# A change to a kernel

A Trainium2 kernel in raw Bass. Each change is traced through the code before it is run; then its result is given, and at the end why.

## The inputs

From the reference program:

~~~python
D_MODEL = 1024
BATCH = 1
SEQ = 256
DEPTH = 2
N_MEM = 256
EPS = 1e-6
A_WIDTH = 512
CONV_WIDTH = 3
POOL_WINDOWS = (2, 4, 8, 16)
POOL_GROUP = 128
B_WIDTH = 512
C_HEADS = 8
C_LATENT = 128
C_HEAD_DIM = 64
IDX_HEADS = 8
IDX_DIM = 64
DSA_TOPK_MAX = 256
Q_BLOCK = 128
REL_BUCKETS = 32
REL_MAX_DIST = 128
D_HEADS = 4
D_KEY = 128
D_VAL = 128
CHUNK = 64
X_HEADS = 4
X_HEAD_DIM = 256
N_KEYS = 128
N_EXPERTS = 16384
PEER_HEADS = 8
PEER_QDIM = 256
PEER_HALF = 128
PEER_TOPK = 16
PEER_BLOCK = 128
EVEN_SPLITS = (512, 512, 512, 512)
ODD_SPLITS = (1024, 128, 512, 64, 8, 512, 512, 512, 512)
EVEN_IN = 2048
ODD_IN = 3784
MIX_WIDTH = 1024
BLOCK = 128
MLA_HEADS = 8
MLA_Q_LORA = 256
MLA_KV_LORA = 128
MLA_NOPE = 64
MLA_ROPE = 32
MLA_V = 64
ROPE_BASE = 10000.0
DIL_HEADS = 8
DIL_HEAD_DIM = 64
DIL_PATTERNS = ((128, 1), (512, 4), (2048, 16))
SWA_Q_HEADS = 16
SWA_KV_HEADS = 2
SWA_HEAD_DIM = 64
SWA_WINDOW = 128
D_FF = -(-8 * D_MODEL // (3 * 256)) * 256
N_ODD = DEPTH // 2
def setup_inputs(seed=0):
    out = dict(first_inputs(seed))
    for name, value in second_inputs(seed + 1).items():
        if name != "x":
            out[name + "_2"] = value
    return out
def setup_inputs(seed=0):
    import zlib
    import numpy as np
    out = dict(_drawn_inputs(seed))
    spreads = {}
    factors = {'even_pool_scale': 2.901,
     'odd_kv_norm': 8.0,
     'odd_hg_norm': 6.684,
     'mem_norm': 5.988,
     'xattn_norm': 7.456,
     'peer_norm': 4.487,
     'e_q_norm_2': 7.498,
     'e_kv_norm_2': 4.002,
     'ffn_norm_2': 2.745,
     'o_sinks_2': 3.558}
    for name, (base, spread) in spreads.items():
        noise = np.random.default_rng([zlib.crc32(name.encode()), seed]).standard_normal(out[name].shape)
        drawn = base * np.exp(spread * noise) if base else spread * noise
        out[name] = __import__('jax').numpy.asarray(drawn.astype(out[name].dtype))
    for name, factor in factors.items():
        out[name] = (out[name] * factor).astype(out[name].dtype)
    return out
~~~

## The kernel

This version passes the check below. Parts that the changes do not touch are left out, as marked.

~~~python
from contextlib import ExitStack
import concourse.bass as bass
from concourse import mybir
import numpy as np
P = 128
T = 256
NT = T // P
D = 1024
DC = D // P
EPS = 1e-6
BLK = 1024
SLOTS = 2
# ... lines 13 to 17 left out
HIGH = 3.3e38
# ... lines 19 to 23 left out
D_FF = 2816
FC = D_FF // P
# ... lines 26 to 43 left out
NORMS = [("mix0", DC, "mix_norm", 0), ("mem", DC, "mem_norm", 0), ("x0", DC, "xattn_norm", 0),
         ("peer0", DC, "peer_norm", 0), ("mix1", DC, "mix_norm", 8), ("x1", DC, "xattn_norm", 8),
         ("peer1", DC, "peer_norm", 8), ("final", DC, "final_norm", 0), ("mix2", DC, "attn_norm_2", 0),
         ("ffn0", DC, "ffn_norm_2", 0), ("mix3", DC, "attn_norm_2", 8), ("ffn1", DC, "ffn_norm_2", 8),
         ("final2", DC, "final_norm_2", 0)]
NORM_NO = {n[0]: i for i, n in enumerate(NORMS)}
GATHERED = [n[0] for n in NORMS if n[0] not in ("mix0", "mem", "x0")]
GATHERS = DC - 2
ADDS = {"mix0": "even_out", "x0": "x0o", "peer0": None, "mix1": "odd_out", "x1": "x1o", "peer1": None,
        "mix2": "e_out", "ffn0": "ffn0d", "mix3": "o_out", "ffn1": "ffn1d"}
# ... lines 54 to 60 left out
POOLED = AHEAD + 3
# ... lines 62 to 71 stand in the diff
            for b in range(per):
                blocks.append(((name, m, b), (name, m)))
# ... lines 74 to 82 left out
        for tt in range(NT):
            for half in range(2):
                g((kind, "OT", tt, half), "both")
    def norm(name):
        g(("norm", name), "act")
# ... lines 88 to 109 left out
        for b, ms in enumerate(PEER_MS):
# ... lines 111 to 119 left out
        for tt in range(NT):
# ... lines 121 to 136 left out
        g(("pool", j), "both")
# ... lines 138 to 144 stand in the diff
            blocks.append((("odd_in", m, 0), ("odd_in", m)))
# ... lines 146 to 148 left out
                g(("level", lv, half), "dve")
# ... lines 150 to 158 stand in the diff
    odd_in(IK)
    for tt in range(NT):
# ... lines 161 to 200 left out
    for tt in range(NT):
# ... lines 202 to 213 left out
    for tt in range(NT):
# ... lines 215 to 232 left out
    for tt in range(NT):
# ... lines 234 to 241 left out
def build_stacks(nc, x, mem, vecs, cst, w_stream, iw_w, sinks, rel_bias, c_cnt, c_neg, c_masks, c_bucket,
                 c_rope, c_dil, c_swa, out):
    groups, blocks = plan_groups()
    NO = {key: n for n, (key, _) in enumerate(groups)}
    BNO = {key: n for n, (key, _) in enumerate(blocks)}
    reader = ["dve" if r == "both" else r for _, r in groups]
# ... lines 248 to 253 left out
    bank_of, before, holder, turn = [], [], {}, 0
    for n, (key, _) in enumerate(groups):
        turned = ("peer0turned", "peer1turned")
# ... lines 257 to 262 left out
    with ExitStack() as ctx:
        def sb(name, shape, dt=F32):
            return ctx.enter_context(nc.sbuf_tensor(name, shape, dt))
        def sem(name):
            return ctx.enter_context(nc.semaphore(name))
        def stage(*wanted):
            with ExitStack() as scope:
                held = [scope.enter_context(nc.sbuf_tensor(name, [P] + list(shape), dt)) for name, shape, dt in wanted]
                return [t[tuple([slice(None)] * (len(w[1]) + 1))] for t, w in zip(held, wanted)]
# ... lines 272 to 276 left out
        _, memH, memL = stage(("mem_before", [MEM0], F32), ("memH", [DC, T], F32R), ("memL", [DC, T], F32R))
        _, att_L, att_P, att_PT, att_O, att_OTH, att_OTL = stage(
            ("att_before", [ATT0], F32), ("att_L", [DEEP, 258], F32), ("att_P", [DEEP, 258], F32),
            ("att_PT", [DEEP, 256], F32), ("att_O", [2, 1024], F32), ("att_OTH", [8, 256], F32R),
            ("att_OTL", [8, 256], F32R))
# ... lines 282 to 290 left out
        _, rel_bucket, rel_rows = stage(("rel_before", [MEM0 - 1024], F32), ("rel_bucket", [512], F32),
                                        ("rel_rows", [512], F32))
        x_k, x_v, x_q = stage(("x_k", [8, 256], F32), ("x_v", [2, 1024], F32), ("x_q", [8, 256], F32))
        pr_qH, pr_qL, pr_s, pr_w, pr_v, pr_i, pr_if, pr_c, pr_cw, pr_eq, pr_m, x1_k, x1_v = stage(
            ("pr_qH", [16, 256], F32R), ("pr_qL", [16, 256], F32R), ("pr_s", [2, 16, 128], F32),
# ... lines 296 to 301 stand in the diff
            od_yH, od_yL, od_neg, od_rel, od_sc, hg_A, hg_f, hg_QL0, hg_QL1, hg_KL0, hg_KL1, hg_dq, hg_dk, \
            hg_dq1, hg_dk1, hg_mask, hg_S, hg_X = stage(
# ... lines 304 to 316 left out
        ml_cq, ml_ckv, ml_kr, ml_qB, ml_kB, ml_vB, ml_nH, ml_nL, ml_q, ml_k, ml_vA, ml_rope, ml_t, ml_neg, \
            ml_dil, ml_nf = stage(
                ("ml_cq", [2, 256], F32), ("ml_ckv", [256], F32), ("ml_kr", [2, 256], F32), ("ml_qB", [4, 256], F32),
                ("ml_kB", [4, 256], F32), ("ml_vB", [2, 512], F32),
                ("ml_nH", [3, 256], F32R), ("ml_nL", [3, 256], F32R), ("ml_q", [8, 256], F32),
# ... lines 322 to 331 stand in the diff
        act_in, wgtH, wgtL = stage(("act_in", [4, T], F32), ("wgtH", [2, T], F32R), ("wgtL", [2, T], F32R))
        sb("shared", [P, DC * T])
        hnH, hnL = sb("hnH", [P, DC, T], F32R), sb("hnL", [P, DC, T], F32R)
# ... lines 335 to 337 left out
        root_sb = act_out[:, 0, :]
# ... lines 339 to 344 left out
        small = sb("small", [P, 96])
        eps = small[:, 80:81]
# ... lines 347 to 350 left out
        relb_dram = nc.dram_tensor("relb_rows", [P, 8, 512], F32, kind="Internal").ap()
# ... lines 352 to 356 left out
        hn, memn, pr_q, wgt = (hnH, hnL), (memH, memL), (pr_qH, pr_qL), (wgtH, wgtL)
        ident, ones, iota = con[:, 0:128], con[:, 128:256], con[:, 256:384]
        def V(name, c):
            return vec[:, VOFF[name] + c:VOFF[name] + c + 1]
# ... lines 361 to 365 left out
        group_done = sem("group_done")
        read_by = {"act": sem("read_by_act"), "dve": sem("read_by_dve")}
# ... lines 368 to 371 left out
        values, highs = sem("values"), sem("highs")
        sq_done, hn_done, gathered = sem("sq_done"), sem("hn_done"), sem("squares_gathered")
# ... lines 374 to 384 left out
        act_parked = [sem(f"act_parked{i}") for i in range(2)]
        act_back = [sem(f"act_back{i}") for i in range(4)]
        act_sums, dve_sums = sem("act_sums"), sem("dve_sums")
        bucket_in, table_out, rows_out = [sem(n) for n in ("bucket_in", "rel_table_out", "relb_rows_out")]
        lb_max, lb_exp = sem("lb_max"), sem("lb_exp")
        hg_sig, hg_ln, hg_diff, hg_exp, hg_prod = [sem(n) for n in ("hg_sig", "hg_ln", "hg_diff", "hg_exp", "hg_prod")]
        ho_sq_s, silu_s, hg_y = sem("ho_squares"), sem("hg_silu"), sem("hg_y")
        ckv_sq_s, ckvn_s, rel_used = sem("ckv_sq"), sem("ckvn"), sem("rel_used")
# ... lines 393 to 398 stand in the diff
        def last_read(b):
# ... lines 400 to 407 left out
        def split_high(eng, b, i=0):
# ... lines 409 to 423 left out
        def split_low(eng, b, i=0):
# ... lines 425 to 432 left out
        def feed(eng, n):
            if id(eng) not in fed:
                return
            nxt, split, own = fed[id(eng)]
            while nxt < len(blocks) and (nxt < NBUF or last_read(nxt - NBUF) < n):
                if own(nxt):
# ... lines 439 to 450 stand in the diff
        for kind in ("x0", "dsa", "x1", "mla", "swa"):
# ... lines 452 to 456 left out
        X_SCALE = 256 ** -0.5
# ... lines 458 to 469 left out
        def probs_done(eng, kind, j):
            if kind in ("x0", "x1"):
                read_of(eng, (kind, "S", j))
            else:
                feed(eng, NO[(kind, "S", j)])
# ... lines 475 to 483 stand in the diff
            npairs = len(blocks) // 2
# ... lines 485 to 575 left out
        def _(pe):
            at = [0]
            stands = [0]
            def bank(key):
                n = NO[key]
                assert n == at[0], (key, n, at[0])
                at[0] += 1
                reused(n)
                return psum[bank_of[n]]
# ... lines 585 to 600 left out
            def norm(name, parts, ready, base):
                ps = bank(name)
                for c, part in enumerate(parts):
# ... lines 604 to 626 stand in the diff
                            first(k)
                        last = product(ps[0:width, 0:T], both(blk, FULL, slice(k * width, (k + 1) * width)),
# ... lines 629 to 644 stand in the diff
                for k in range(DC):
                    rhs = both(w(wkeys[k // per]), FULL, slice(k % per * cols, (k % per + 1) * cols))
                    for tt, ps in enumerate(held, first):
                        last = product(ps[:, 0:cols], both(src, FULL, k, slice(tt * P, (tt + 1) * P)), rhs,
                                       k == 0, k == DC - 1)
                        if k == DC - 1:
                            last.then_inc(group_done, 1)
# ... lines 652 to 710 left out
            def cross(l):
                x = f"x{l}"
# ... lines 713 to 721 stand in the diff
# ... lines 722 to 726 left out
# ... lines 727 to 735 stand in the diff
                            ps = bank((p + "s", tt, b, f))
# ... lines 737 to 741 left out
                            last.then_inc(group_done, 1)
# ... lines 743 to 814 left out
                for half in range(2):
                    for by in (act_sums, dve_sums):
                        pe.wait_ge(by, 2 * l + half + 1)
                    for c in range(4 * half, 4 * half + 4):
                        ps = bank((p + "turned", c))
                        for tt in range(NT):
                            last = pe.transpose(ps[:, tt * P:(tt + 1) * P], sums[:, tt, c * P:(c + 1) * P], ident)
# ... lines 822 to 831 stand in the diff
                            normed(f, k)
                        last = product(ps[:, 0:T], both(blk, FULL, slice(k * P, (k + 1) * P)), both(hn, FULL, k),
                                       k == 0, k == DC - 1)
                        if k == DC - 1:
                            last.then_inc(group_done, 1)
# ... lines 837 to 863 left out
            def level(*lvs):
                for lv in lvs:
# ... lines 866 to 869 left out
                    for half in range(2):
# ... lines 871 to 875 left out
                        last.then_inc(group_done, 1)
            def scores(tt):
                for hd in range(8):
                    r = slice(64 * (hd % 2), 64 * (hd % 2) + 64)
                    ps = bank(("is", tt, hd))
                    pe.matmul(ps[:, 0:T], od_iq[r, hd // 2, tt * P:(tt + 1) * P], od_ik[r, :],
# ... lines 882 to 891 stand in the diff
                last = pe.transpose(ps[:, s * P:(s + 1) * P], od_ckvn[:, s * P:(s + 1) * P], ident)
            last.then_inc(group_done, 1)
# ... lines 894 to 994 left out
# ... lines 995 to 1004 stand in the diff
                      lambda hd, s: sw_v[:, s, (hd // 8) * 64:(hd // 8 + 1) * 64])
# ... lines 1006 to 1011 left out
        def _(act):
# ... lines 1013 to 1018 left out
            def take(key):
                assert reader[NO[key]] == "act" and rank[NO[key]] == reads[0] + 1, key
                reads[0] += 1
                return filled(act, key)
            def root(key, n, dst=root_sb):
                if key[0] == "norm" and key[1] not in ("mem", "x0"):
                    assert rank[NO[key]] == reads[0] + 1, key
                    reads[0] += 1
                    act.wait_ge(group_done, NO[key] + 1)
                    ps = psum[bank_of[NO[key]]]
                else:
                    ps = take(key)
                act.activation(dst, ps[:, 0:T], ACT.Sqrt, bias=eps,
                               scale=1.0 / n).then_inc(read_by["act"], 1)
            def high(dst, src, key=None):
                if key:
                    read_of(act, key)
                else:
                    splits[0] += 1
                    act.wait_ge(values, splits[0])
                act.activation(dst, src, ACT.Copy).then_inc(highs, 1)
            def high_of(key, dst, scale=1.0, src=lambda ps: ps[:, 0:T]):
                ps = filled(act, key)
                act.activation(dst, src(ps), ACT.Copy, scale=scale).then_inc(bank_high, 1)
            def squares(name):
# ... lines 1044 to 1050 stand in the diff
                        act.wait_ge(x_in, 16)
# ... lines 1052 to 1065 stand in the diff
                            feed(act, NO[("norm", name)] + 1)
            def copy(key, dst, rows=P, cols=T, scale=1.0):
                ps = take(key)
                act.activation(dst, ps[0:rows, 0:cols], ACT.Copy, scale=scale).then_inc(read_by["act"], 1)
            def attention(kind):
# ... lines 1071 to 1107 left out
                for tt in range(NT):
                    for half in range(2):
                        high_of((kind, "OT", tt, half), att_OTH[:, half * 4:half * 4 + 4, tt * P:(tt + 1) * P],
                                src=lambda ps: ps[:, :].rearrange("p (a b) -> p a b", a=4))
            def cross(l):
                x = f"x{l}"
                if l == 0:
                    for m in range(8):
                        copy((x + "k", m), x_k[:, m, :])
                    squares(x)
# ... lines 1118 to 1134 stand in the diff
                                 pr_s[:, tt, 8 * b + 4 * f:8 * b + 4 * f + 4, :].rearrange("p a b -> p (a b)"), cols=512)
# ... lines 1136 to 1217 left out
                        split_high(act, b0 + N_KEYS + 3 + c)
# ... lines 1219 to 1224 stand in the diff
                                   ACT.Copy).then_inc(act_sums, 1)
            def ffn(l):
# ... lines 1227 to 1239 stand in the diff
            act.activation(lbv[:, 8:16], lbv[:, 0:8], ACT.Exp).then_inc(lb_exp, 1)
            act.wait_ge(zero_done, 2)
            ps = take(("relb",))
            act.activation(rel_rows[0:8], ps[0:8, :], ACT.Copy).then_inc(read_by["act"], 1)
            for m in range(16):
                dst = ev_pv[:, m, 16:272] if m < 4 else (ev_u, ev_c, ev_b)[(m - 4) % 3][:, (m - 4) // 3, :]
# ... lines 1246 to 1259 left out
            def odd_in(*ms):
                for m in ms:
                    copy(("odd_in", m), od[m])
# ... lines 1263 to 1269 left out
            def scores(tt):
                for hd in range(8):
                    ps = take(("is", tt, hd))
                    i = tt * 8 + hd
                    if i >= 2:
# ... lines 1275 to 1291 stand in the diff
            odd_in(IQ[1], IQ[2])
# ... lines 1293 to 1349 left out
            for tt in range(NT):
                copy(("va", tt), ml_vA[:, tt, :], cols=512)
# ... lines 1352 to 1361 stand in the diff
            assert reads[0] == seen["act"]
        @block.vector
        def _(dve):
            links, reads, splits = [0], [0], [0]
            fed[id(dve)] = [0, split_low, lambda b: not any(b in r for r in pools)]
            def link(ins):
# ... lines 1368 to 1377 stand in the diff
            def low(dst, src, part):
                splits[0] += 1
                dve.wait_ge(highs, splits[0])
                return dve.tensor_tensor(dst, src, part.bitcast(F32), ALU.subtract)
            def low_of(key, dst, part, src=lambda ps: ps[:, 0:T]):
# ... lines 1383 to 1388 stand in the diff
                dst = h if name == "final" else sq
                H, L = (memH, memL) if name == "mem" else hn
                whole = name in ("final", "final2")
# ... lines 1392 to 1402 stand in the diff
                        if name == "final":
                            gather("mix2", c - 1)
                    if c and not whole:
                        low(L[:, c - 1, :], sq[:, c - 1, :], H[:, c - 1, :]).then_inc(hn_done, 1)
            def gather(name, c):
                if name in GATHERED and 0 < c < DC - 1:
                    done = GATHERS * GATHERED.index(name) + c - 1
                    dve.wait_ge(sq_done, DC * NORM_NO[name] + c + 1)
                    dve.wait_ge(gathered, done)
                    dve.tensor_tensor(sq[:, 0, :], sq[:, 0, :], sq[:, c, :], ALU.add).then_inc(gathered, 1)
            def add(name, nxt):
                for m in range(DC):
# ... lines 1415 to 1420 stand in the diff
                hv = ATT_V[kind]
                for i in range(len(items) + ATT_LAG_O):
                    if i < len(items):
# ... lines 1424 to 1427 left out
                        scale = att_scale(kind, hd)
# ... lines 1429 to 1433 left out
                        else:
                            ps = take((kind, "S", i))
                            L = att_L[:, i % DEEP, :]
# ... lines 1437 to 1464 left out
            def peer(l):
# ... lines 1466 to 1468 left out
                def top16(vals, idx, src, work, n):
# ... lines 1470 to 1478 left out
                    link(last)
# ... lines 1480 to 1487 stand in the diff
                            tt, hp = q // 2, slice(4 * (q % 2), 4 * (q % 2) + 4)
# ... lines 1489 to 1574 left out
                for half in range(2):
# ... lines 1576 to 1601 stand in the diff
                add(f, "final2" if l else "mix3")
# ... lines 1603 to 1644 left out
            for j in range(4):
                ps = take(("pool", j))
                dve.wait_ge(bank_high, both_no[("pool", j)] + 1)
                dve.scalar_tensor_tensor(ycatL[:, 4 + j, :], ps[:, 0:T], V("even_pool_scale", j),
                                         ycatH[:, 4 + j, :].bitcast(F32), ALU.mult,
                                         ALU.subtract).then_inc(read_by["dve"], 1)
            add("mix0", "x0")
# ... lines 1652 to 1660 stand in the diff
                last = dve.tensor_scalar(hg_f[:, hd * T:(hd + 1) * T], hg_f[:, hd * T:(hd + 1) * T],
# ... lines 1662 to 1666 left out
            dve.wait_ge(hg_ln, 1)
# ... lines 1668 to 1673 stand in the diff
# ... lines 1674 to 1800 left out
            for hd in range(8):
                for s in range(2):
                    ps = take(("uq", hd, s))
                    dve.tensor_tensor(ml_t[r, s, :], ps[r, 0:T], ml_rope[r, s, :], ALU.mult).then_inc(read_by["dve"], 1)
                dve.wait_ge(read_by["dve"], reads[0])
# ... lines 1806 to 1808 left out
# ... lines 1809 to 1814 stand in the diff
            add("mix3", "ffn1")
# ... lines 1816 to 1854 left out
    def cut(wt, cols, width=P):
# ... lines 1856 to 1872 left out
    groups, blocks = plan_groups()
    out = np.zeros((len(blocks), P, BLK), np.float32)
    for n, (key, _) in enumerate(blocks):
# ... lines 1876 to 1882 left out
        elif name in ("x0k", "x1k"):
            b = chunk(a["xattn_wkv"][int(name[1])], m)
        elif name in ("x0v", "x1v"):
            wv = a["xattn_wkv"][int(name[1])][:, D + m * 512:D + (m + 1) * 512]
            b = cut(wv[key[2] * 256:(key[2] + 1) * 256], slice(None))
        elif name in ("x0q", "x1q"):
            b = chunk(a["xattn_wq"][int(name[1])], m)
        elif name in ("x0o", "x1o"):
            b = chunk(a["xattn_wo"][int(name[1])], m)
        elif name in ("peer0q", "peer1q"):
            b = chunk(a["peer_wq"][int(name[4])], m)
        elif name in ("peer0key", "peer1key"):
            keys = a["peer_keys"][int(name[4])].reshape(16, P, P)[8 * m:8 * m + 8]
            b = keys.transpose(2, 0, 1).reshape(P, -1)
        elif name in ("peer0u", "peer1u"):
            u = a["peer_u"][int(name[4])][m * P:(m + 1) * P]
            b = u.reshape(P, DC, P).transpose(2, 1, 0).reshape(P, -1)
        elif name in ("peer0v", "peer1v"):
# ... lines 1901 to 1931 left out
        elif name in ("ffn0gu", "ffn1gu"):
            b = chunk(a["f_w_gate_up_2"][int(name[3])], key[2] * FC + m)
        elif name in ("ffn0d", "ffn1d"):
# ... lines 1935 to 1977 left out
~~~

## The check

Each version is built for the chip and then run in the instruction-level simulator with its race detector on. The run must end, and the outputs must be finite and agree with the reference within bounds. A version can fail by a data race, a semaphore race, a deadlock, NaN or inf, wrong values, a read of memory that it has not written, or a refusal by the build. The simulator fills memory that was never written with NaN and refuses most reads of bytes that still belong to an earlier tile.

## Change 1, to the kernel above

~~~diff
--- before.py
+++ after.py
@@ -62,10 +62,17 @@
 LEAD = 3
 PEER_MS = range(9), range(9, 16)
 CKV, IK, IQ, HQ, HF, HG = 8, 9, range(10, 14), range(14, 18), range(18, 22), range(22, 26)
+RAW = {"peer0": [("peer0q", m) for m in range(LEAD)], "peer1": [("peer1q", m) for m in range(LEAD)],
+       "mix1": [("odd_in", m) for m in (CKV, *HF)], "x1": [("x1q", m) for m in range(8)],
+       "mix3": [("swa_in", m) for m in range(9)],
+       "ffn0": [("ffn0gu", m, s) for m in range(FC) for s in range(2)],
+       "ffn1": [("ffn1gu", m, s) for m in range(FC) for s in range(2)]}
+RAW_KEYS = {key for keys in RAW.values() for key in keys}
+REWRITTEN = ["peer0", "mix1", "peer1"]
 def plan_groups():
     groups, blocks = [], []
     def g(key, reader):
-        groups.append((key, reader))
+        groups.append((key, "dve" if key in RAW_KEYS else reader))
     def lin(name, n, reader, per=1):
         for m in range(n):
             g((name, m), reader)
@@ -138,7 +145,6 @@
     lin("even_out", 8, "dve")
     cross(0)
     peer(0)
-    norm("mix1")
     def odd_in(*ms):
         for m in ms:
             g(("odd_in", m), "act")
@@ -150,9 +156,11 @@
     def scores(tt):
         for h in range(8):
             g(("is", tt, h), "act")
-    odd_in(CKV, *HF)
+    odd_in(CKV, *HF[0:2])
+    norm("mix1")
+    odd_in(*HF[2:4], *HQ[0:2])
     g(("ckv_sq",), "act")
-    odd_in(*HQ)
+    odd_in(*HQ[2:4])
     g(("ckvT",), "act")
     odd_in(*IQ)
     levels(1)
@@ -296,6 +304,7 @@
             ("pr_w", [16, 128], F32), ("pr_v", [2, 16, 16], F32), ("pr_i", [2, 16, 16], F32),
             ("pr_if", [2, 16, 16], F32), ("pr_c", [8, 256], F32), ("pr_cw", [8, 256], F32), ("pr_eq", [2048], F32),
             ("pr_m", [14, 8, 16], F32), ("x1_k", [2, 256], F32), ("x1_v", [2, 512], F32))
+        pr_raw = pr_eq[:, 0:LEAD * T].rearrange("p (a b) -> p a b", a=LEAD)
         pr_tv, pr_px, pr_pa, pr_pb, pr_paf, pr_pbf = [pr_m[:, k] for k in range(6)]
         pr_e, pr_g, pr_i1, pr_i2 = [[pr_m[:, 6 + 2 * k], pr_m[:, 7 + 2 * k]] for k in range(4)]
         od_q, od_ckv, od_ik, od_iq, od_hq, od_hf, od_hg, od_hi, od_ckvn, od_ckvT, od_iw, od_sel, od_relb, \
@@ -322,10 +331,12 @@
                 ("ml_k", [8, 256], F32), ("ml_vA", [2, 512], F32), ("ml_rope", [2, 256], F32),
                 ("ml_t", [2, 256], F32), ("ml_neg", [2, 256], F32), ("ml_dil", [16, 256], F32),
                 ("ml_nf", [3, 256], F32))
-        sw_q, sw_k, sw_v, sw_bias = stage(("sw_q", [8, 256], F32), ("sw_k", [256], F32), ("sw_v", [2, 128], F32),
-                                          ("sw_bias", [32, 256], F32))
-        ff_s, ff_f, ff_aH, ff_aL = stage(("ff_s", [2, 256], F32), ("ff_f", [2, 256], F32),
-                                         ("ff_aH", [FC, 256], F32R), ("ff_aL", [FC, 256], F32R))
+        sw_q, sw_k, sw_v, sw_bias, sw_own = stage(
+            ("sw_q", [8, 256], F32), ("sw_k", [256], F32), ("sw_v", [2, 128], F32), ("sw_bias", [32, 256], F32),
+            ("sw_own", [2, 128], F32))
+        ff_s, ff_f, ff_g, ff_u, ff_aH, ff_aL = stage(
+            ("ff_s", [2, 256], F32), ("ff_f", [2, 256], F32), ("ff_g", [2, 256], F32), ("ff_u", [2, 256], F32),
+            ("ff_aH", [FC, 256], F32R), ("ff_aL", [FC, 256], F32R))
         sb("arena", [P, 32768])
         (sq,) = stage(("sq", [DC, T], F32))
         (onehot,) = stage(("onehot", [16, P], F32))
@@ -393,6 +404,9 @@
         cq_sq_s, mla_n, mla_qk, ff_low = sem("cq_sq"), sem("mla_normed"), sem("mla_qk"), sem("ff_low")
         sinks_turned = sem("sinks_turned")
         eps_set, sink_set = sem("eps_set"), sem("sink_set")
+        raw_q = sem("unnormed_queries_low")
+        raw_low, raw_read = sem("unnormed_low"), sem("unnormed_chunk_read")
+        silu_made, acts_made, own_roots = [sem(n) for n in ("ffn_silu_made", "ffn_acts_made", "roots_by_token")]
         out_done, ffd_done, rows_done = sem("out_done"), sem("ffn_down_block_done"), sem("row_block_done")
         def freed_by(b):
             return blocks[b][1]
@@ -439,12 +453,14 @@
                     split(eng, nxt)
                 nxt += 1
             fed[id(eng)][0] = nxt
-        def read_of(eng, key):
+        def read_of(eng, key, feeding=True):
             n = NO[key]
-            feed(eng, n)
+            if feeding:
+                feed(eng, n)
             eng.wait_ge(read_by[reader[n]], rank[n])
-        def filled(eng, key):
-            feed(eng, NO[key])
+        def filled(eng, key, feeding=True):
+            if feeding:
+                feed(eng, NO[key])
             eng.wait_ge(group_done, NO[key] + 1)
             return psum[bank_of[NO[key]]]
         att_base, probs_base, _b, _q = {}, {}, 0, 0
@@ -475,9 +491,19 @@
                 eng.wait_ge(att_probs, probs_base[kind] + j + 1)
         def added(eng, name, c=DC - 1):
             if name in ("peer0", "peer1"):
-                read_of(eng, (name + "turned", c))
+                read_of(eng, (name + "turned", c), eng is not act_engine)
             else:
                 read_of(eng, (ADDS[name], c))
+        act_engine = nc.scalar
+        def follows(name):
+            adds = {"final": "peer1", "final2": "ffn1"}.get(name)
+            order = list(ADDS)
+            return adds or order[order.index(name) - 1]
+        def rewrite_after(eng, name, c):
+            if c < DC - 1:
+                eng.wait_ge(raw_read, (DC - 1) * REWRITTEN.index(name) + c + 1)
+            else:
+                eng.wait_ge(group_done, NO[RAW[name][-1]] + 1)
         block = ctx.enter_context(nc.Block())
         @block.sync
         def _(sp):
@@ -604,23 +630,34 @@
                     pe.wait_ge(ready, base + c + 1)
                     last = pe.matmul(ps[:, 0:T], ones, part, start=(c == 0), stop=(c == len(parts) - 1))
                 last.then_inc(group_done, 1)
+            def sums_of(name, ps):
+                pe.wait_ge(gathered, GATHERS * (GATHERED.index(name) + 1))
+                pe.matmul(ps[:, 0:T], ones, sq[:, 0, :], start=True, stop=False)
+                pe.wait_ge(sq_done, DC * NORM_NO[name] + DC)
+                pe.matmul(ps[:, 0:T], ones, sq[:, DC - 1, :], start=False, stop=True).then_inc(group_done, 1)
             def rms(name):
-                i = NORM_NO[name]
                 if name in GATHERED:
-                    ps = bank(("norm", name))
-                    pe.wait_ge(gathered, GATHERS * (GATHERED.index(name) + 1))
-                    pe.matmul(ps[:, 0:T], ones, sq[:, 0, :], start=True, stop=False)
-                    pe.wait_ge(sq_done, DC * i + DC)
-                    pe.matmul(ps[:, 0:T], ones, sq[:, DC - 1, :], start=False, stop=True).then_inc(group_done, 1)
+                    sums_of(name, bank(("norm", name)))
                     return
-                norm(("norm", name), [sq[:, c, :] for c in range(DC)], sq_done, DC * i)
+                norm(("norm", name), [sq[:, c, :] for c in range(DC)], sq_done, DC * NORM_NO[name])
+            def raw_ready(name, k):
+                if name in REWRITTEN:
+                    pe.wait_ge(raw_low, DC * REWRITTEN.index(name) + k + 1)
+                else:
+                    normed(name, k)
+            def chunk_read(name, key, k, last):
+                if name in REWRITTEN and key == RAW[name][-1] and k < DC - 1:
+                    last.then_inc(raw_read, 1)
             def normed(name, c):
                 pe.wait_ge(hn_done, DC * NORM_NO[name] + c + 1)
-            def lin(name, ms, src, nk=DC, per=1, width=P, rows=T, first=None, ready=None):
+            def lin(name, ms, src, nk=DC, per=1, width=P, rows=T, first=None, ready=None, norm_of=None):
                 ms = list(ms)
                 lead = ms[0:LEAD] if first is not None else []
+                summed = bank(("norm", norm_of)) if lead and norm_of and norm_of != "mix1" else None
                 held = [bank((name, m)) for m in lead]
                 for k in range(nk if lead else 0):
+                    if summed is not None and k == 2:
+                        sums_of(norm_of, summed)
                     for m, ps in zip(lead, held):
                         blk = w((name, m, 0))
                         if m == lead[0]:
@@ -629,16 +666,20 @@
                                        both(src, FULL, k), k == 0, k == nk - 1)
                         if k == nk - 1:
                             last.then_inc(group_done, 1)
+                        chunk_read(norm_of, (name, m), k, last)
+                if norm_of == "mix1":
+                    rms("mix1")
                 for m in ms[len(lead):]:
                     ps = bank((name, m))
                     for k in range(nk):
                         blk = w((name, m, k // 8))
-                        if ready and m == ms[0]:
+                        if ready and m == ms[len(lead)]:
                             ready(k)
                         last = product(ps[0:width, 0:T], both(blk, FULL, slice(k % 8 * width, (k % 8 + 1) * width)),
                                        both(src, FULL, k), k == 0, k == nk - 1)
                         if nk > DC and k in (7, 15):
                             last.then_inc(ffd_done, 1)
+                        chunk_read(norm_of, (name, m), k, last)
                     last.then_inc(group_done, 1)
             def token_major(keys, wkeys, src, cols=512, first=0):
                 held, per = [bank(key) for key in keys], DC // len(wkeys)
@@ -713,9 +754,7 @@
                 if l == 0:
                     normed("mem", DC - 1)
                     keys_values(0)
-                else:
-                    rms(x)
-                lin(x + "q", range(8), hn, first=lambda k: normed(x, k))
+                lin(x + "q", range(8), hn, first=lambda k: normed(x, k), norm_of=x if l else None)
                 if l:
                     pe.wait_ge(kv_back_in, 32)
                 spin(6)
@@ -727,9 +766,12 @@
                 lin(x + "o", range(8), (att_OTH, att_OTL))
             def peer(l):
                 p = f"peer{l}"
-                rms(p)
                 for b in range(2):
-                    lin(p + "q", PEER_MS[b], hn, first=(lambda k: normed(p, k)) if b == 0 else None)
+                    if b == 0:
+                        lin(p + "q", PEER_MS[0], hn, first=lambda k: raw_ready(p, k), ready=lambda k: normed(p, k),
+                            norm_of=p)
+                    else:
+                        lin(p + "q", PEER_MS[1], hn)
                     read_of(pe, (p + "q", 8 * b + 7))
                     for tt in range(NT):
                         for f in range(2):
@@ -822,10 +864,12 @@
                         last.then_inc(group_done, 1)
             def ffn(l):
                 f = f"ffn{l}"
-                rms(f)
                 pairs = [(m, s) for m in range(FC) for s in range(2)]
+                summed = bank(("norm", f))
                 held = [bank((f + "gu", m, s)) for m, s in pairs[0:LEAD]]
                 for k in range(DC):
+                    if k == 2:
+                        sums_of(f, summed)
                     for (m, s), ps in zip(pairs, held):
                         blk = w((f + "gu", m, s))
                         if (m, s) == (0, 0):
@@ -882,10 +926,10 @@
                               start=True, stop=True).then_inc(group_done, 1)
             def gate_rows(tt):
                 token_major([("hi", tt)], [("hi", kp) for kp in range(4)], hn, first=tt)
-            rms("mix1")
-            lin("odd_in", [CKV, *HF], hn, first=lambda k: normed("mix1", k))
+            lin("odd_in", [CKV, *HF], hn, first=lambda k: raw_ready("mix1", k), norm_of="mix1")
+            lin("odd_in", HQ[0:2], hn, ready=lambda k: normed("mix1", k))
             norm(("ckv_sq",), [sq[:, 0, :]], ckv_sq_s, 0)
-            lin("odd_in", HQ, hn)
+            lin("odd_in", HQ[2:4], hn)
             ps = bank(("ckvT",))
             pe.wait_ge(ckvn_s, 1)
             for s in range(2):
@@ -995,10 +1039,10 @@
             read_of(pe, ("mla", "OT", NT - 1, 1))
             lin("e_out", range(8), (att_OTH, att_OTL))
             ffn(0)
-            rms("mix3")
-            lin("swa_in", range(9), hn, first=lambda k: normed("mix3", k))
+            lin("swa_in", range(9), hn, first=lambda k: normed("mix3", k), norm_of="mix3")
             token_major([("sv", tt) for tt in range(NT)], [("sv",)], hn, cols=128)
             spin(6)
+            read_of(pe, ("swa_in", 8))
             read_of(pe, ("sv", 1))
             attention("swa", lambda hd: [half_rows(sw_q, hd % 8, hd // 8)],
                       lambda hd: [sw_k[64 * (hd // 8):64 * (hd // 8) + 64, :]],
@@ -1044,7 +1088,10 @@
                 i = NORM_NO[name]
                 src = mem_raw if name == "mem" else h
                 act.activation(small[:, 81:82], eps, ACT.Sqrt)
+                _, _, gain, col = NORMS[i]
                 for c in range(DC):
+                    if i >= NORM_NO["x0"] and ADDS.get(follows(name)) and c < DC - 1 if name != "mix2" else False:
+                        feed(act, NO[(ADDS[follows(name)], c)] + 1)
                     if name == "mem":
                         act.wait_ge(mem_in, 16)
                     elif name == "mix0":
@@ -1052,14 +1099,30 @@
                     elif name == "mix2":
                         act.wait_ge(hn_done, DC * NORM_NO["final"] + c + 1)
                     else:
-                        adds = {"final": "peer1", "final2": "ffn1"}.get(name)
-                        order = list(ADDS)
-                        added(act, adds or order[order.index(name) - 1], c)
+                        added(act, follows(name), c)
                     if i and c == 0 and name != "mix2":
                         act.wait_ge(hn_done, DC * i)
                     act.activation(sq[:, c, :], src[:, c, :], ACT.Square).then_inc(sq_done, 1)
+                    if name in RAW:
+                        act.activation(hnH[:, c, :], h[:, c, :], ACT.Copy, scale=V(gain, col + c)).then_inc(highs, 1)
+                if name in RAW:
+                    feed(act, NO[RAW[name][0]])
+                if name == "mix1":
+                    feed(act, NO[RAW[name][0]] + 1)
                 root(("norm", name), D)
-                if name not in ("final", "final2"):
+                if name == "final":
+                    feed(act, NO[("norm", name)] + 1)
+                if name in REWRITTEN:
+                    for c in range(DC):
+                        splits[0] += 1
+                        act.wait_ge(values, splits[0])
+                        rewrite_after(act, name, c)
+                        act.activation(hnH[:, c, :], sq[:, c, :], ACT.Copy).then_inc(highs, 1)
+                        if name == "mix1" and c in (2, 5):
+                            feed(act, NO[RAW[name][c // 2]] + 1)
+                        if name != "mix1" and c == 6:
+                            feed(act, NO[RAW[name][0]] + 1)
+                elif name not in ("final", "final2") and name not in RAW:
                     for c in range(DC):
                         high((memH if name == "mem" else hnH)[:, c, :], sq[:, c, :])
                         if c == 1:
@@ -1118,17 +1181,20 @@
                     for hh in range(2):
                         for tt in range(NT):
                             copy((x + "v", hh, tt), x_v[:, tt, hh * 512:(hh + 1) * 512], cols=512)
+                    for m in range(8):
+                        copy((x + "q", m), x_q[:, m, :], scale=X_SCALE)
                 else:
                     squares(x)
-                for m in range(8):
-                    copy((x + "q", m), x_q[:, m, :], scale=X_SCALE)
                 attention(x)
             def peer(l):
                 p = f"peer{l}"
                 squares(p)
                 for b in range(2):
                     for m in PEER_MS[b]:
-                        high_of((p + "q", m), pr_q[0][:, m, :])
+                        if m < LEAD:
+                            high(pr_q[0][:, m, :], pr_raw[:, m, :], (p + "q", m))
+                        else:
+                            high_of((p + "q", m), pr_q[0][:, m, :])
                     for tt in range(NT):
                         for f in range(2):
                             copy((p + "s", tt, b, f),
@@ -1219,6 +1285,7 @@
                 for b in range(b0 + 2 * N_KEYS, b0 + 2 * N_KEYS + 3):
                     split_high(act, b)
                 fed[id(act)][0] = b0 + 2 * N_KEYS + 3
+                act.activation(small[:, 83:84], eps, ACT.Sqrt)
                 act.wait_ge(v_done, (l + 1) * N_KEYS)
                 for half in range(2):
                     act.activation(sums[:, 0, half * 512:(half + 1) * 512], psacc[half][:, :],
@@ -1227,13 +1294,15 @@
                 f = f"ffn{l}"
                 squares(f)
                 for m in range(FC):
-                    ps = take((f + "gu", m, 0))
-                    if m >= 2:
-                        read_of(act, (f + "gu", m - 2, 1))
-                    act.activation(ff_s[:, m % 2, :], ps[:, 0:T], ACT.Silu).then_inc(read_by["act"], 1)
+                    read_of(act, (f + "gu", m, 0))
+                    act.activation(ff_s[:, m % 2, :], ff_g[:, m % 2, :], ACT.Silu).then_inc(silu_made, 1)
                     if m:
-                        high(ff_aH[:, m - 1, :], ff_f[:, (m - 1) % 2, :], (f + "gu", m - 1, 1))
-                high(ff_aH[:, FC - 1, :], ff_f[:, (FC - 1) % 2, :], (f + "gu", FC - 1, 1))
+                        feed(act, NO[(f + "gu", m - 1, 1)])
+                        act.wait_ge(acts_made, l * FC + m)
+                        act.activation(ff_aH[:, m - 1, :], ff_f[:, (m - 1) % 2, :], ACT.Copy).then_inc(highs, 1)
+                feed(act, NO[(f + "gu", FC - 1, 1)])
+                act.wait_ge(acts_made, (l + 1) * FC)
+                act.activation(ff_aH[:, FC - 1, :], ff_f[:, (FC - 1) % 2, :], ACT.Copy).then_inc(highs, 1)
             act.wait_ge(eps_set, 1)
             squares("mix0")
             act.wait_ge(lb_max, 1)
@@ -1275,17 +1344,16 @@
                         act.wait_ge(rel_used, i - 1)
                     act.activation(od_rel[:, i % 2, :], ps[:, 0:T], ACT.Relu,
                                    scale=64 ** -0.5).then_inc(read_by["act"], 1)
-            odd_in(CKV)
-            act.wait_ge(read_by["act"], reads[0])
+            read_of(act, ("odd_in", CKV))
             act.activation(sq[:, 0, :], od_ckv, ACT.Square).then_inc(ckv_sq_s, 1)
-            odd_in(*HF)
-            root(("ckv_sq",), 128)
-            act.wait_ge(read_by["act"], reads[0])
+            read_of(act, ("odd_in", HF[3]))
             act.activation(hg_f.rearrange("p (a b) -> p a b", a=4), od_hf, ACT.Sigmoid).then_inc(hg_sig, 1)
             odd_in(HQ[0])
             act.wait_ge(hg_prod, 1)
             act.activation(hg_f, hg_f, ACT.Ln).then_inc(hg_ln, 1)
-            odd_in(*HQ[1:4])
+            odd_in(HQ[1])
+            root(("ckv_sq",), 128)
+            odd_in(*HQ[2:4])
             copy(("ckvT",), od_ckvT.rearrange("p a b -> p (a b)"))
             odd_in(IQ[0])
             decays(2)
@@ -1352,10 +1420,9 @@
             attention("mla")
             ffn(0)
             squares("mix3")
-            for m in range(9):
-                copy(("swa_in", m), sw_q[:, m, :] if m < 8 else sw_k)
+            act.wait_ge(own_roots, NT)
             for tt in range(NT):
-                copy(("sv", tt), sw_v[:, tt, :], cols=P)
+                copy(("sv", tt), sw_v[:, tt, :], cols=P, scale=small[:, 48 + tt:49 + tt])
             attention("swa")
             ffn(1)
             squares("final2")
@@ -1368,10 +1435,10 @@
                 links[0] += 1
                 ins.then_inc(chain_v, 1)
                 dve.wait_ge(chain_v, links[0])
-            def take(key):
+            def take(key, feeding=True):
                 assert reader[NO[key]] == "dve" and rank[NO[key]] == reads[0] + 1, key
                 reads[0] += 1
-                return filled(dve, key)
+                return filled(dve, key, feeding)
             def root(key, dst=root_sb):
                 read_of(dve, key)
                 link(dve.reciprocal(dst, dst))
@@ -1383,6 +1450,17 @@
                 ps = take(key)
                 dve.wait_ge(bank_high, both_no[key] + 1)
                 dve.tensor_tensor(dst, src(ps), part.bitcast(F32), ALU.subtract).then_inc(read_by["dve"], 1)
+            def scaled(key, dst, scale=1.0):
+                ps = take(key)
+                return dve.scalar_tensor_tensor(dst, ps[:, 0:T], scale, root_sb, ALU.mult, ALU.mult)
+            def raw_lower(name, c):
+                if name in RAW and c >= 0:
+                    _, _, gain, col = NORMS[NORM_NO[name]]
+                    splits[0] += 1
+                    dve.wait_ge(highs, splits[0])
+                    dve.scalar_tensor_tensor(hnL[:, c, :], h[:, c, :], V(gain, col + c), hnH[:, c, :].bitcast(F32),
+                                             ALU.mult, ALU.subtract).then_inc(
+                                                 raw_low if name in REWRITTEN else hn_done, 1)
             def rms(name):
                 _, _, gain, col = NORMS[NORM_NO[name]]
                 src = mem_raw if name == "mem" else h
@@ -1392,11 +1470,21 @@
                 n = NO[("norm", name)]
                 if name in ("mem", "x0"):
                     feed(dve, n)
+                if name in RAW:
+                    feed(dve, NO[RAW[name][0]])
+                if name == "mix1":
+                    feed(dve, NO[RAW[name][0]] + 1)
                 dve.wait_ge(read_by["act"], rank[n])
                 link(dve.reciprocal(root_sb, root_sb))
+                if name in RAW and name not in REWRITTEN:
+                    return
                 for c in range(DC + 1):
-                    if c == 3:
+                    if c == 3 and name not in RAW:
                         feed(dve, n + 1)
+                    if name == "mix1" and c in (3, 6):
+                        feed(dve, NO[RAW[name][(c - 1) // 2]] + 1)
+                    if name in REWRITTEN and name != "mix1" and c == 7:
+                        feed(dve, NO[RAW[name][0]] + 1)
                     if c < DC:
                         dve.scalar_tensor_tensor(dst[:, c, :], src[:, c, :], V(gain, col + c), root_sb,
                                                  ALU.mult, ALU.mult).then_inc(hn_done if whole else values, 1)
@@ -1415,6 +1503,8 @@
                     ps = take((ADDS[name], m))
                     dve.tensor_tensor(h[:, m, :], h[:, m, :], ps[:, 0:T], ALU.add).then_inc(read_by["dve"], 1)
                     gather(nxt, m - 1)
+                    raw_lower(nxt, m - 1)
+                raw_lower(nxt, DC - 1)
             def attention(kind):
                 items = attention_items(kind)
                 base = att_base[kind]
@@ -1480,8 +1570,13 @@
                     for q in range(n):
                         last = dve.max_index(idx[:, q, 8:16], vals[:, q, 8:16], work[:, q, :])
                     link(last)
+                for m in range(LEAD):
+                    scaled((p + "q", m), pr_raw[:, m, :]).then_inc(read_by["dve"], 1)
+                for m in range(LEAD):
+                    low(pr_q[1][:, m, :], pr_raw[:, m, :], pr_q[0][:, m, :]).then_inc(raw_q, 1)
+                dve.wait_ge(raw_q, LEAD * (l + 1))
                 for b in range(2):
-                    for m in range(8 * b, 8 * b + 8):
+                    for m in range(8 * b or LEAD, 8 * b + 8):
                         low_of((p + "q", m), pr_q[1][:, m, :], pr_q[0][:, m, :])
                         if b and m % 2 == 1:
                             q = (m - 9) // 2
@@ -1576,26 +1671,36 @@
                     dve.tensor_copy(sums[:, 1, half * 512:(half + 1) * 512], psacc[2 + half][:, :]).then_inc(dve_sums, 1)
                 dve.wait_ge(h_back_in, 16 * (l + 1))
                 for c in range(DC):
-                    ps = take((p + "turned", c))
+                    ps = take((p + "turned", c), False)
                     dve.tensor_tensor(h[:, c, :], h_back[:, c, :], ps[:, 0:T], ALU.add).then_inc(read_by["dve"], 1)
                     gather("final" if l else "mix1", c - 1)
+                    raw_lower("final" if l else "mix1", c - 1)
+                raw_lower("final" if l else "mix1", DC - 1)
             def cross(l):
                 x = f"x{l}"
                 rms(x)
                 if l == 0:
                     dve.wait_ge(table_out, 16)
+                else:
+                    for m in range(8):
+                        scaled((x + "q", m), x_q[:, m, :], X_SCALE).then_inc(read_by["dve"], 1)
                 attention(x)
                 add(x, f"peer{l}")
             def ffn(l):
                 f = f"ffn{l}"
                 rms(f)
+                def gate(m):
+                    ps = take((f + "gu", m, 0))
+                    dve.tensor_tensor(ff_g[:, m % 2, :], ps[:, 0:T], root_sb, ALU.mult).then_inc(read_by["dve"], 1)
                 for m in range(FC):
-                    read_of(dve, (f + "gu", m, 0))
-                    ps = take((f + "gu", m, 1))
+                    gate(m)
+                    scaled((f + "gu", m, 1), ff_u[:, m % 2, :]).then_inc(read_by["dve"], 1)
+                    dve.wait_ge(read_by["dve"], reads[0])
+                    dve.wait_ge(silu_made, l * FC + m + 1)
                     if m >= 2:
                         dve.wait_ge(ff_low, l * FC + m - 1)
-                    dve.tensor_tensor(ff_f[:, m % 2, :], ff_s[:, m % 2, :], ps[:, 0:T],
-                                      ALU.mult).then_inc(read_by["dve"], 1)
+                    dve.tensor_tensor(ff_f[:, m % 2, :], ff_s[:, m % 2, :], ff_u[:, m % 2, :],
+                                      ALU.mult).then_inc(acts_made, 1)
                     if m:
                         low(ff_aL[:, m - 1, :], ff_f[:, (m - 1) % 2, :], ff_aH[:, m - 1, :]).then_inc(ff_low, 1)
                 low(ff_aL[:, FC - 1, :], ff_f[:, (FC - 1) % 2, :], ff_aH[:, FC - 1, :]).then_inc(ff_low, 1)
@@ -1652,9 +1757,9 @@
             cross(0)
             peer(0)
             rms("mix1")
-            root(("ckv_sq",))
-            dve.scalar_tensor_tensor(od_ckvn, od_ckv, V("odd_kv_norm", 0), root_sb, ALU.mult,
-                                     ALU.mult).then_inc(ckvn_s, 1)
+            scaled(("odd_in", CKV), od_ckv).then_inc(read_by["dve"], 1)
+            for hd in range(4):
+                scaled(("odd_in", HF[hd]), od_hf[:, hd, :]).then_inc(read_by["dve"], 1)
             dve.wait_ge(odd_in_s, 32)
             dve.wait_ge(hg_sig, 1)
             for hd in range(4):
@@ -1668,6 +1773,9 @@
             hg_ones = hg_KL[1]
             dve.wait_ge(zero_done, 7)
             link(dve.tensor_tensor_scan(hg_A, hg_ones, hg_f, 0.0, ALU.mult, ALU.add))
+            root(("ckv_sq",))
+            dve.scalar_tensor_tensor(od_ckvn, od_ckv, V("odd_kv_norm", 0), root_sb, ALU.mult,
+                                     ALU.mult).then_inc(ckvn_s, 1)
             qf, kf = od_hq.rearrange("p a b -> p (a b)"), hg_k.rearrange("p a b -> p (a b)")
             A3, q3, k3 = [b.rearrange("p (h o s) -> p h o s", o=2, s=P) for b in (hg_A, qf, kf)]
             def halves(buf, odd, s):
@@ -1809,6 +1917,11 @@
             add("mix2", "ffn0")
             ffn(0)
             rms("mix3")
+            for tt in range(NT):
+                dve.tensor_tensor_reduce(sw_own[:, tt, :], root_sb[:, tt * P:(tt + 1) * P], ident, 1.0, 0.0, ALU.mult,
+                                         ALU.max, small[:, 48 + tt:49 + tt]).then_inc(own_roots, 1)
+            for m in range(9):
+                scaled(("swa_in", m), sw_q[:, m, :] if m < 8 else sw_k).then_inc(read_by["dve"], 1)
             dve.wait_ge(sw_in, 16)
             dve.wait_ge(sinks_turned, 1)
             attention("swa")
~~~

### Trace

1. The diff, in order.
   - Plan: `RAW`, `RAW_KEYS` and `REWRITTEN` are new. RAW groups become reader "dve", and norm("mix1") moves after HF[1].
   - Buffers: `pr_raw` views pr_eq[0:768]. New `sw_own`, `ff_g`, `ff_u`.
   - Semaphores: raw_q, raw_low, raw_read, silu_made, acts_made, own_roots.
   - Helpers: `feeding` flags, `follows`, `rewrite_after`.
   - PE: `sums_of` at k == 2, raw_ready, chunk_read, and a new odd_in order.
   - ACT: squares also copies h*gain into hnH, and three norms rewrite hnH. x1q, swa_in and gate reads leave ACT.
   - DVE: `scaled`, `raw_lower`, early return in rms, a later ckv root, a diagonal reduce into small[:, 48:50].

2. Arithmetic. Is the delayed norm equal to the old one? h*gain enters the matmul, and the per-token reciprocal root multiplies the T columns of the result. root_sb is the same on all partitions because `ones` makes the sum. x1q also carries X_SCALE. sv has tokens on partitions, so it needs a column: root * ident, max with 0, gives the diagonal because roots are positive. HQ, IQ and later groups use the rewritten hn. The algebra holds.

3. highs against DVE splits. peer0: ACT increments 8 raw and 8 rewritten, then 3 queries. DVE waits 8 in raw_lower, 8 in rms's low, 3 in `low(pr_q[1]...)`. x1, mix3 and ffn: 8 and 8, then FC and FC inside ffn. Both sides keep one order. ACT's own splits follow `values`, which among the norms only peer0, mix1, peer1 and the untouched mix0, mem, x0 and mix2 now increment; non-rewritten RAW norms return before that loop. Counts agree.

4. hn_done. raw_lower adds 8 for x1, mix3, ffn0 and ffn1; for REWRITTEN the eight come from the later low, raw_low carrying the first eight. So `DC * NORM_NO[name]` stays the base. raw_low for mix1 starts at 8*1, peer1 at 16, matching the REWRITTEN order in time.

5. Can hnH be rewritten under a reading PE? peer0: key (peer0q, 2) is the last lead at each k; its final product increments raw_read for k = 0..6. `rewrite_after` waits c+1, or 8.. and 15.. for later names, i.e. base 7*index. c = 7 waits group_done of q2. For mix1 the key is HF[3], read after the leads in its own k loop, so the same seven increments occur. The Trainium skill states that matmuls start and complete in program order, so the last reader's increment covers earlier ones. hnL is written by low after the rewritten high, so it is covered too.

6. Does the raw write to hnH or hnL meet earlier readers? Chunk c waits for the add of c, and that add took a PE group issued after all earlier hn matmuls (x0o, turned, odd_out, e_out and so on). DVE's raw_lower reads h[:, c] after waiting on highs, whose ACT copy waited for the DVE add to complete, so the same-engine read after write carries a semaphore.

7. Group order. `lin` takes bank(norm) before the leads for peer, x1 and mix3, and calls rms after CKV, HF0, HF1 for mix1. Plan for mix1: CKV, HF0, HF1, norm, HF2, HF3, HQ0, HQ1, ckv_sq, HQ2, HQ3. PE issues the same. With k == 2, the norm completes before the leads, whose k = 7 comes later, so group_done keeps its meaning. `m == ms[len(lead)]` is m = 3 for peer and ms[0] without a lead.

8. Can mix1 lock? DVE's rms needs ACT's rewrite, which needs HF3's matmul, while CKV, HF0, HF1 are unread until rms ends. From CKV to HF3 are six groups; the printed lines use a rotating bank list whose details are left out. HF3's weight is the fifth block: both engines feed `NO[RAW[name][0]] + 1` before the norm wait, which splits through CKV + NBUF. NBUF is on an omitted line; four suffices. ACT then feeds RAW[1] at c = 2 and RAW[2] at c = 5; DVE at c = 3 and 6, before its values 3 and 6. ACT needs only values 2 and 5 by then. No cycle appears.

9. peer's feed: ACT at c = 6, DVE at c = 7 before value 7; ACT's c = 6 needs value 6 only. Fine. After peer, fed sits three blocks ahead, which covers the three leads without feeding in `turned`.

10. ckv section. ACT Square waits read_of CKV; Sigmoid waits HF[3]; `root(("ckv_sq",))` overwrites root_sb only after HF[3]'s scaled read. ACT ranks: norm, HQ0, HQ1, ckv_sq, HQ2. hg_prod needs hg_sig and not ACT's copy of HQ0, so HQ0 before it does not block. By DVE's take of HF3 the blocks that HQ0 and HQ1 use are already fed. sq[:, 0] was last read by lows issued before CKV's scaled. Closed.

11. peer queries. pr_raw written by DVE, ACT high waits its read_by count, low waits highs, raw_q is waited before q3, and PE waits q7's DVE count, which follows. pr_eq's later writers are on DVE after the lows. pr_raw has 3*256 = 768 of 2048 elements.

12. ffn at m = 0, 10, 21. DVE writes ff_g, ff_u, waits its own count, then silu_made m+1. ff_g[m%2] is rewritten after silu_made m-1 was waited. ff_s[m%2] is rewritten after ACT waited acts_made m-1 one trip before. ff_f waits ff_low m-1, whose low also implies ACT's copy. ACT's trip m needs gate m and acts m-1; DVE's low m-1 needs ACT's copy after silu m. The chain moves forward; the last copy waits acts_made (l+1)*22.

13. swa. sw_own and small[:, 48:50] come from DVE, after `link` on the reciprocal; ACT waits own_roots 2 before using them as a scale, a legal [P,1] operand. PE gains read_of(swa_in, 8), which the old ACT order implied. x1's matching wait is on omitted lines, as is any other use of small 48 and 49. Is the tensor_tensor_reduce legal? Both tensors are SBUF, all 128 partitions; the Trainium skill does not say its argument order.

14. Space: sw stage reaches 11008 floats, ff 13312, both far under the 32768 of the arena. The ff growth covers 12288 to 13312, where only finished stage data can be placed by the printed lines.

15. Forecast: no fault follows from the printed lines. The riskiest access is ACT's rewrite of hnH while HF[3] or q2 is read; `eng.wait_ge(raw_read, (DC - 1) * REWRITTEN.index(name) + c + 1)` closes it. What remains is a feed or bank deadlock in omitted lines. A pass is expected.

Verdict before the run: it passes the check (chance of passing: 77 in 100).

### Result

The version passed the check. It also gave the right result on a Trainium2 chip.

## Why change 1 passed

A near version failed with a data race:

~~~text
RaceCondition: Single-core race (core 0)
READ(sw_k) without proper synchronization with prior op WRITE(sw_k) which is DVE instruction #3681, but this READ is only synchronized with DVE instructions through #3678.
Prior Instruction I-20908 : DVE TensorScalarPtr wait:S[group_done]>=569 out=[dt.float32@sw_k_set:[[256, 128], [1, 256]]] in=[dt.float32@bank7_set:[[512, 128], [1, 256]], 1, dt.float32@act_out_set:[[512, 128], [1, 256]]] op0=AluOpType.mult reverse0=False op1=AluOpType.mult reverse1=False apply_transpose=False is_tensor_scalar_addr=False is_scalar_tensor_tensor=True is_tensor_tensor_scan=False negate_second_output=False  update:S[read_by_dve]++1
[cut]
~~~

From that version to this one:

~~~diff
--- before.py
+++ after.py
@@ -1043,4 +1043,5 @@
             token_major([("sv", tt) for tt in range(NT)], [("sv",)], hn, cols=128)
             spin(6)
+            read_of(pe, ("swa_in", 8))
             read_of(pe, ("sv", 1))
             attention("swa", lambda hd: [half_rows(sw_q, hd % 8, hd // 8)],
~~~

The change moves the `swa_in` reads from ACT to DVE: `scaled(("swa_in", m), sw_q[:, m, :] if m < 8 else sw_k)`. Before it, ACT copied all nine `swa_in` groups and then the `sv` groups, each incrementing `read_by["act"]`, so `read_of(pe, ("sv", 1))` also covered `sw_k`.

Now `sv` stays on ACT. Its copies wait for `own_roots` and their matmuls, and DVE increments `own_roots` before any `scaled` of `swa_in`. The `sv` wait therefore says nothing about `sw_k`.

The added `read_of(pe, ("swa_in", 8))` waits on `read_by["dve"]` at the rank of the ninth and last of these writes, which covers `sw_q` too.

The near version lacks only that line. Its message names DVE #3681, a TensorScalarPtr with output `sw_k`, operand `act_out` (where `root_sb` lies) and `update:S[read_by_dve]++1`: the `scaled` write for m = 8. The reader knew DVE only through #3678.

The rule, from the code and the message: a reader on another engine needs a wait that the write itself must precede, either on the writer's semaphore or on one raised after it, as `raw_low` on DVE covers ACT's copy into `hnH`. The big-picture page of the Trainium skill agrees that engines run in parallel and synchronize only through semaphores.

The trace in hindsight. The forecast was right. Step 13 decided it: "PE gains read_of(swa_in, 8), which the old ACT order implied" is the line whose absence raced. It closed in one clause, without tracing that `own_roots` precedes the `scaled` writes, and step 15 ranked the `hnH` rewrite as riskier.



Steps 8 to 11 rest partly on left-out lines (`NBUF`, bank choice, DVE's feeding in peer, the `hg_prod` lines, the later writers of `pr_eq`); step 13 leaves x1's wait and other uses of `small` columns open, and step 14 guesses what else lies at 12288 to 13312. The simulator pass settles these doubts for the check, including that the build accepts `tensor_tensor_reduce`. The reported chip run gave the right result.

To carry over. When a change moves a buffer's writer to another engine, find each reader that was covered by a later count on the old engine, and check that it now waits on the new writer's own semaphore, or on a count that follows it, up to the last write.
